# A change to a kernel

A Trainium2 kernel in Tile. Each change is traced through the code before it is run; then its result is given, and at the end why.

## The inputs

From the reference program:

~~~python
D_MODEL = 1024
BATCH = 1
SEQ = 4096
DEPTH = 1
CHUNK = 64
EPS = 1e-6
D_MIX = D_MODEL
A_WIDTH = D_MIX // 4
A_HEADS = 4
A_HEAD_DIM = A_WIDTH // A_HEADS
SGU_BLOCK = 128
B_WIDTH = D_MIX // 4
POOL_WINDOWS = (2, 4, 8, 16)
B_GROUPS = len(POOL_WINDOWS)
B_GROUP_DIM = B_WIDTH // B_GROUPS
C_WIDTH = D_MIX - A_WIDTH - B_WIDTH
C_HEADS = 8
C_HEAD_DIM = C_WIDTH // C_HEADS
CONV_WIDTH = 4
LRU_C = 8.0
SPLIT_SIZES = (A_WIDTH, A_WIDTH, A_WIDTH, B_WIDTH, B_WIDTH, C_WIDTH, C_WIDTH)
D_IN = sum(SPLIT_SIZES)
SPLIT_POINTS = tuple(int(v) for v in np.cumsum(SPLIT_SIZES)[:-1])
kernel_name = 'hybrid_sgu_pool_rglru_parallel_heads'
_drawn_inputs = setup_inputs
def setup_inputs(seed: int = 0) -> dict:
    key = jax.random.key(seed)
    ks = jax.random.split(key, 20)
    f32 = jnp.float32
    x = jax.random.normal(ks[0], (BATCH, SEQ, D_MODEL), f32)
    norm_g = 1.0 + 0.1 * jax.random.normal(ks[1], (DEPTH, D_MODEL), f32)
    w_in = jax.random.normal(ks[2], (DEPTH, D_MODEL, D_IN), f32) * D_MODEL ** -0.5
    sgu_norm_g = 1.0 + 0.1 * jax.random.normal(ks[3], (DEPTH, A_WIDTH), f32)
    sgu_w = jax.random.normal(ks[4], (DEPTH, A_HEADS, SGU_BLOCK, SGU_BLOCK), f32) * SGU_BLOCK ** -0.5
    sgu_b = 1.0 + 0.1 * jax.random.normal(ks[5], (DEPTH, A_HEADS, SGU_BLOCK), f32)
    pool_w = jax.random.normal(ks[6], (DEPTH, B_GROUPS, B_GROUP_DIM, B_GROUP_DIM), f32) * B_GROUP_DIM ** -0.5
    pool_b = 0.02 * jax.random.normal(ks[7], (DEPTH, B_WIDTH), f32)
    pool_scale = 1.0 + 0.1 * jax.random.normal(ks[8], (DEPTH, B_WIDTH), f32)
    conv_w = jax.random.normal(ks[9], (DEPTH, CONV_WIDTH, C_WIDTH), f32) * CONV_WIDTH ** -0.5
    conv_b = 0.02 * jax.random.normal(ks[10], (DEPTH, C_WIDTH), f32)
    lru_wa = jax.random.normal(ks[11], (DEPTH, C_HEADS, C_HEAD_DIM, C_HEAD_DIM), f32) * C_HEAD_DIM ** -0.5
    lru_ba = 0.02 * jax.random.normal(ks[12], (DEPTH, C_WIDTH), f32)
    lru_wx = jax.random.normal(ks[13], (DEPTH, C_HEADS, C_HEAD_DIM, C_HEAD_DIM), f32) * C_HEAD_DIM ** -0.5
    lru_bx = 0.02 * jax.random.normal(ks[14], (DEPTH, C_WIDTH), f32)
    u = jax.random.uniform(ks[15], (DEPTH, C_WIDTH), f32, 0.9, 0.999)
    a0 = u ** (1.0 / LRU_C)
    lru_lambda = jnp.log(a0) - jnp.log1p(-a0)
    branch_norm_g = 1.0 + 0.1 * jax.random.normal(ks[16], (DEPTH, D_MIX), f32)
    w_out = jax.random.normal(ks[17], (DEPTH, D_MIX, D_MODEL), f32) * D_MIX ** -0.5
    final_g = 1.0 + 0.1 * jax.random.normal(ks[18], (D_MODEL,), f32)
    return {'x': x, 'norm_g': norm_g, 'w_in': w_in, 'sgu_norm_g': sgu_norm_g, 'sgu_w': sgu_w,
            'sgu_b': sgu_b, 'pool_w': pool_w, 'pool_b': pool_b, 'pool_scale': pool_scale,
            'conv_w': conv_w, 'conv_b': conv_b, 'lru_wa': lru_wa, 'lru_ba': lru_ba,
            'lru_wx': lru_wx, 'lru_bx': lru_bx, 'lru_lambda': lru_lambda,
            'branch_norm_g': branch_norm_g, 'w_out': w_out, 'final_g': final_g}
def setup_inputs(seed=0):
    import zlib
    import numpy as np
    out = dict(_drawn_inputs(seed))
    spreads = {}
    factors = {'sgu_norm_g': 12.946, 'sgu_b': 10.163, 'pool_b': 7.492, 'lru_ba': 29.703, 'lru_bx': 26.156}
    for name, (base, spread) in spreads.items():
        noise = np.random.default_rng([zlib.crc32(name.encode()), seed]).standard_normal(out[name].shape)
        drawn = base * np.exp(spread * noise) if base else spread * noise
        out[name] = __import__('jax').numpy.asarray(drawn.astype(out[name].dtype))
    for name, factor in factors.items():
        out[name] = (out[name] * factor).astype(out[name].dtype)
    return out
~~~

## The kernel

This version passes the check below. Parts that the changes do not touch are left out, as marked.

~~~python
import math
from contextlib import ExitStack
import concourse.bass as bass
import concourse.tile as tile
from concourse import mybir
from concourse._compat import with_exitstack
from concourse.masks import make_identity
F16 = mybir.dt.float16
F32 = mybir.dt.float32
F32R = mybir.dt.float32r
I32 = mybir.dt.int32
AF = mybir.ActivationFunctionType
ALU = mybir.AluOpType
AX = mybir.AxisListType
P = 128
D = 1024
S = 4096
T = 512
NCH = S // T
KT = D // P
NB = T // P
EPS = 1e-6
WINDOWS = (2, 4, 8, 16)
NG, CW, CB, BA, BX, LAM, PB, PS, BG, INVW, WM, ICNT = 0, 8, 24, 28, 32, 36, 40, 42, 44, 52, 54, 56
SG = ICNT + 32
NPAR = SG + 2
U0, V0, AZ0, BX0, BZ0, CX0, CZ0 = 0, 256, 512, 768, 1024, 1280, 1792
GROUPS = (CX0, V0, U0, CX0 + 256, AZ0, CZ0, BX0, CZ0 + 256, BZ0)
BY_SUM = (V0, U0)
BY_SQUARES = (CZ0, CZ0 + 256, BZ0, AZ0)
GI = {c: i for i, c in enumerate(GROUPS)}
@with_exitstack
def hybrid_kernel(ctx, tc, xT, x, w_in, w_out, par, sgu_wT, sgu_b, pool_w, gates_w, final_g, out):
    nc = tc.nc
    V, A, G, PE = nc.vector, nc.scalar, nc.gpsimd, nc.tensor
    PSUM = bass.MemoryType.PSUM
    cst = ctx.enter_context(tc.tile_pool(name="cst", bufs=1))
    wts = ctx.enter_context(tc.tile_pool(name="wts", bufs=1))
    big = ctx.enter_context(tc.tile_pool(name="big", bufs=2))
    hp = ctx.enter_context(tc.tile_pool(name="hp", bufs=1))
    yp = ctx.enter_context(tc.tile_pool(name="yp", bufs=1))
    zp = ctx.enter_context(tc.tile_pool(name="zp", bufs=8))
    tmp = ctx.enter_context(tc.tile_pool(name="tmp", bufs=2))
    sml = ctx.enter_context(tc.tile_pool(name="sml", bufs=2))
    acc = ctx.enter_context(tc.tile_pool(name="acc", bufs=4, space=PSUM))
    aux = ctx.enter_context(tc.tile_pool(name="aux", bufs=4, space=PSUM))
    drm = ctx.enter_context(tc.tile_pool(name="drm", bufs=4, space=bass.MemoryType.DRAM))
    prm = cst.tile([P, NPAR], F32, name="prm")
    nc.sync.dma_start(out=prm, in_=par)
    def pc(c, n=1):
        return prm[:, c:c + n]
    means = cst.tile([P, 64], F32, name="means")
    G.memset(means[:, 0:32], 1.0 / 512)
    G.memset(means[:, 32:64], 1.0 / 256)
    mhalf = cst.tile([P, 12], F32, name="mhalf")
    V.memset(mhalf, -0.5)
    def exponent(dst, src):
        V.tensor_single_scalar(dst.bitcast(I32), src.bitcast(I32), 0x7F800000, op=ALU.bitwise_and)
    ones = cst.tile([P, P], F32, name="ones")
    V.memset(ones, 1.0)
    ident = cst.tile([P, P], F32, name="ident")
    make_identity(nc, ident)
    def col(name, n=1):
        return cst.tile([P, n], F32, name=name)
    def scr(name, n=1):
        return sml.tile([P, n], F32, name=name, bufs=2 if n < 3 else 1)
    def allmax(dst, src):
        maxima(src)(dst)
    def maxima(src):
        n = src.shape[-1]
        ps_ = aux.tile([P, T], F32, name="aux")
        PE.matmul(ps_[0:n, 0:P], src, ident, start=True, stop=True)
        mx = scr("amx")
        V.tensor_reduce(out=mx[0:n, 0:1], in_=ps_[0:n, 0:P], axis=AX.X, op=ALU.max)
        if n > 1:
            dg = scr("adg", n)
            V.tensor_scalar(out=dg[0:n, :], in0=ident[0:n, 0:n], scalar1=mx[0:n, 0:1], scalar2=None, op0=ALU.mult)
        else:
            dg = mx
        def spread(dst):
            PE.matmul(ps_[:, P:P + n], ones[0:n, :], dg[0:n, 0:n], start=True, stop=True)
            V.tensor_scalar_max(dst, ps_[:, P:P + n], 1e-30)
        return spread
    m = scr("wm")
    V.tensor_reduce(out=m, in_=pc(NG, 8), axis=AX.X, op=ALU.max, apply_absolute_value=True)
    ma = scr("wma")
    allmax(ma, m)
    eg = col("eg")
    exponent(eg, ma)
    ieg = scr("ws")
    V.reciprocal(out=ieg, in_=eg)
    gp = col("gp", 8)
    V.tensor_scalar(out=gp, in0=pc(NG, 8), scalar1=ieg, scalar2=512.0, op0=ALU.mult, op1=ALU.mult)
    WORK = {"t": 2, "th": 2, "a0": 1, "a1": 1, "tr": 1, "ti": 2, "cv": 1, "ext": 1, "ch": 2, "sq": 1, "Rx": 1}
    def work(shape, tag, dt=F32):
        return tmp.tile(shape, dt, name=tag, tag=tag, bufs=WORK[tag])
    def prep_first():
        xs = []
        ms = aux.tile([P, NB], F32, name="aux")
        for k in range(KT):
            xt = zp.tile([P, T], F32, name="hz")
            nc.sync.dma_start(out=xt, in_=xT[k * P:(k + 1) * P, 0:T])
            xs.append(xt)
            sq = work([P, T], ("a0", "a1", "t", "t", "ti", "ti", "a0", "a1")[k])
            A.activation(out=sq, in_=xt, func=AF.Square)
            for b in range(NB):
                PE.matmul(ms[:, b:b + 1], sq[:, b * P:(b + 1) * P], ones[:, 0:1], start=(k == 0 and b == 0), stop=(k == KT - 1 and b == NB - 1))
        load_group(0)
        rs = sml.tile([P, NB], F32, name="xrs")
        V.tensor_scalar(out=rs, in0=ms, scalar1=1.0 / D, scalar2=EPS, op0=ALU.mult, op1=ALU.add)
        G.tensor_tensor(out=rs, in0=rs, in1=mhalf[:, 0:NB], op=ALU.pow)
        rb = work([P, NB, P], "ti")
        R = aux.tile([P, T], F32, name="aux")
        for b in range(NB):
            V.tensor_scalar(out=rb[:, b, :], in0=ones, scalar1=rs[:, b:b + 1], scalar2=None, op0=ALU.mult)
            PE.matmul(R[:, b * P:(b + 1) * P], rb[:, b, :], ident, start=True, stop=True)
        h0 = wts.tile([P, 2, KT, T], F16, name="h0", tag="woh")
        for k, xt in enumerate(xs):
            hh, hl = h0[:, 0, k, :], h0[:, 1, k, :]
            V.scalar_tensor_tensor(out=xt, in0=xt, scalar=gp[:, k:k + 1], in1=R, op0=ALU.mult, op1=ALU.mult)
            behind.append(A.copy(out=hh, in_=xt).ins)
            behind.append((V if k % 2 else G).tensor_tensor(out=hl, in0=xt, in1=hh, op=ALU.subtract).ins)
        del behind[:-3]
        return [(h0[:, 0, k, :], h0[:, 1, k, :]) for k in range(KT)]
    def behind_last():
        return tc.issue_after(next(i for i in reversed(nc.cur_bb.bb.instructions) if i.engine == mybir.EngineType.Activation))
    stats = {}
    def stat_loads(n, bs):
        if n < NCH:
            for b in bs:
                xt = big.tile([P, D], F32, name="big")
                nc.sync.dma_start(out=xt, in_=x[n * T + b * P:n * T + (b + 1) * P, :])
                stats[b] = xt
    def stat_squares(n, bs):
        if n < NCH:
            if 0 in bs:
                stats["s"] = sml.tile([P, NB], F32, name="xssq")
            with behind_last():
                for b in bs:
                    A.activation(out=stats[b], in_=stats[b], func=AF.Square, accum_out=stats["s"][:, b:b + 1])
    def prep_stats(n):
        ssq = stats["s"]
        rs = sml.tile([P, NB], F32, name="xrs")
        V.tensor_scalar(out=rs, in0=ssq, scalar1=1.0 / D, scalar2=EPS, op0=ALU.mult, op1=ALU.add)
        G.tensor_tensor(out=rs, in0=rs, in1=mhalf[:, 0:NB], op=ALU.pow)
        rd = drm.tile([T], F32, name="rxd")
        nc.sync.dma_start(out=rd.rearrange("(b p) -> p b", p=P), in_=rs)
        R = work([P, T], "Rx")
        nc.sync.dma_start(out=R, in_=rd.partition_broadcast(P))
        return R
    hkeep = []
    def prep_h(n, R, ks=range(KT), hs=None):
        if not hkeep:
            for nm in ("hh", "hl"):
                hkeep.append(hp.tile([P, KT, T], F16, name=nm, tag=nm))
        hs = hs or []
# ... lines 157 to 165 left out
    group_dma, spare = {}, []
    wgh, wgl, ev, ev2 = [], [], col("ev", 9), col("ev2", 9)
    def load_group(g):
        open_group(g)()
    def open_group(g):
        c0 = GROUPS[g]
        m4 = sml.tile([P, 4], F32, name="wm4")
        if g == 2:
            spare.append(wts.tile([P, 2, KT, 256], F32, name="spare", tag="wol"))
        if g in (2, 3, 8):
            st = spare[0][:, g % 2, :, :]
        else:
            pool, tag = {0: (yp, "yl"), 1: (yp, "yh"), 4: (hp, "hh"), 5: (hp, "hl"), 6: (yp, "yl"), 7: (yp, "yh")}[g]
            st = pool.tile([P, KT, 256], F32, name=f"st{g}", tag=tag)
        hi = wts.tile([P, KT, 256], F16, name=f"wh{g}")
        for hf in range(2):
            t = st[:, 4 * hf:4 * hf + 4, :]
            group_dma[g] = nc.sync.dma_start(out=t, in_=w_in[hf * 512:(hf + 1) * 512, c0:c0 + 256].rearrange("(k p) c -> p k c", p=P))
            if c0 in BY_SUM:
                A.activation(out=hi[:, 4 * hf:4 * hf + 4, :], in_=t, func=AF.Abs, accum_out=m4[:, hf:hf + 1])
            elif c0 in BY_SQUARES:
                for i in range(2):
                    A.activation(out=hi[:, 4 * hf + 2 * i:4 * hf + 2 * i + 2, :], in_=t[:, 2 * i:2 * i + 2, :], func=AF.Square, accum_out=m4[:, 2 * hf + i:2 * hf + i + 1])
            else:
                V.tensor_reduce(out=m4[:, hf:hf + 1], in_=t, axis=AX.XY, op=ALU.max, apply_absolute_value=True)
        m = scr("wm")
        V.tensor_reduce(out=m, in_=m4[:, 0:4 if c0 in BY_SQUARES else 2], axis=AX.X, op=ALU.max)
        spread = maxima(m)
        lo = wts.tile([P, KT, 256], F16, name=f"wl{g}")
        wgh.append(hi)
        wgl.append(lo)
        def scale():
            ma = scr("wma")
            spread(ma)
            e = scr("we")
            up = 0
            if c0 in BY_SQUARES:
                V.tensor_scalar(out=e.bitcast(I32), in0=ma.bitcast(I32), scalar1=1, scalar2=0x7F800000, op0=ALU.logical_shift_right, op1=ALU.bitwise_and)
                up = 64
            else:
                exponent(e, ma)
            s = scr("ws")
            V.reciprocal(out=s, in_=e)
            V.tensor_scalar_mul(s, s, 2.0 ** (13 - up))
            V.tensor_scalar(out=ev[:, g:g + 1], in0=e, scalar1=eg, scalar2=2.0 ** (up - 22), op0=ALU.mult, op1=ALU.mult)
            V.tensor_scalar_mul(ev2[:, g:g + 1], ev[:, g:g + 1], 0.5)
            for hf in range(2):
                sl = slice(hf * 4, hf * 4 + 4)
                A.mul(out=hi[:, sl, :], in_=st[:, sl, :], mul=s)
                V.scalar_tensor_tensor(out=lo[:, sl, :], in0=st[:, sl, :], scalar=s, in1=hi[:, sl, :], op0=ALU.mult, op1=ALU.subtract)
        return scale
    def evc(c):
        g = GI[c]
        return ev[:, g:g + 1]
    behind = []
    hs = prep_first()
    later = ExitStack()
    for i in behind:
        later.enter_context(tc.issue_after(i))
    load_group(1)
    def stacked_weights(src, hi, lo, e):
        n = src.shape[1]
        w = big.tile([P, n, P], F32, name="gw", tag="big")
        nc.sync.dma_start(out=w, in_=src)
        m = scr("wm")
        V.tensor_reduce(out=m, in_=w, axis=AX.XY, op=ALU.max, apply_absolute_value=True)
        ma = scr("wma")
        allmax(ma, m)
        exponent(e, ma)
        g = scr("ws")
        V.reciprocal(out=g, in_=e)
        V.tensor_scalar_mul(g, g, 2.0 ** 13)
        A.mul(out=w, in_=w, mul=g)
        G.memset(hi, 0.0)
        G.memset(lo, 0.0)
        for q in range(2):
            h = slice(64 * q, 64 * q + 64)
            A.copy(out=hi[h, :, h], in_=w[h, :, h])
            G.tensor_tensor(out=lo[h, :, h], in0=w[h, :, h], in1=hi[h, :, h], op=ALU.subtract)
    cvw, cvb, isc, gsc = col("cvw", 16), col("cvb", 4), col("isc", 2), col("gsc", 2)
    gh = cst.tile([P, 8, P], F16, name="gh")
    gl = cst.tile([P, 8, P], F16, name="gl")
    ge = col("ge")
    stacked_weights(gates_w, gh, gl, ge)
    hb = col("hb", 8)
    V.tensor_scalar_mul(hb, pc(BA, 8), 0.5)
    def conv_scale(q):
        sl = slice(2 * q, 2 * q + 2)
        w8 = cvw[:, 8 * q:8 * q + 8]
        V.tensor_scalar(out=w8, in0=pc(CW + 8 * q, 8), scalar1=evc(CX0 + 256 * q), scalar2=2.0 ** 20, op0=ALU.mult, op1=ALU.mult)
        mc = scr("we", 2)
        V.tensor_reduce(out=mc, in_=w8.rearrange("p (j k) -> p j k", k=4), axis=AX.X, op=ALU.add, apply_absolute_value=True)
        ab = scr("ab", 2)
        V.scalar_tensor_tensor(out=ab, in0=pc(CB + 2 * q, 2), scalar=-1.0, in1=pc(CB + 2 * q, 2), op0=ALU.mult, op1=ALU.max)
        V.scalar_tensor_tensor(out=mc, in0=mc, scalar=2.0 ** 14, in1=ab, op0=ALU.mult, op1=ALU.add)
        mc1 = scr("wm")
        V.tensor_reduce(out=mc1, in_=mc, axis=AX.X, op=ALU.max)
        mc2 = scr("wma")
        allmax(mc2, mc1)
        ic = isc[:, q:q + 1]
        exponent(ic, mc2)
        V.tensor_scalar_mul(ic, ic, 2.0 ** -14)
        sc = scr("ws")
        V.reciprocal(out=sc, in_=ic)
        V.tensor_scalar(out=w8, in0=w8, scalar1=sc, scalar2=None, op0=ALU.mult)
        V.tensor_scalar(out=cvb[:, sl], in0=pc(CB + 2 * q, 2), scalar1=sc, scalar2=None, op0=ALU.mult)
        V.tensor_scalar(out=gsc[:, q:q + 1], in0=ge, scalar1=ic, scalar2=2.0 ** -14, op0=ALU.mult, op1=ALU.mult)
    spt = work([P, 36], "a1")
    nl = spt[:, 0:4]
    V.tensor_scalar_mul(nl, pc(LAM, 4), -1.0)
    na = spt[:, 4:8]
    V.tensor_tensor(out=na, in0=nl, in1=pc(LAM, 4), op=ALU.min)
    eb = spt[:, 8:12]
    V.memset(eb, math.e)
    ex = spt[:, 12:16]
    G.tensor_tensor(out=ex, in0=eb, in1=na, op=ALU.pow)
    den = spt[:, 16:20]
    V.tensor_scalar_add(den, ex, 2.0)
    V.reciprocal(out=den, in_=den)
    ss = spt[:, 20:24]
    V.tensor_tensor(out=ss, in0=ex, in1=den, op=ALU.mult)
    s2_ = spt[:, 24:28]
    V.tensor_tensor(out=s2_, in0=ss, in1=ss, op=ALU.mult)
    at = spt[:, 28:32]
    V.memset(at, 1.0 / 17)
    for k in range(15, 0, -2):
        V.tensor_tensor(out=at, in0=at, in1=s2_, op=ALU.mult)
        V.tensor_scalar_add(at, at, 1.0 / k)
    V.tensor_tensor(out=at, in0=at, in1=ss, op=ALU.mult)
    V.tensor_scalar_max(nl, nl, 0.0)
    sp = spt[:, 32:36]
    V.scalar_tensor_tensor(out=sp, in0=at, scalar=2.0, in1=nl, op0=ALU.mult, op1=ALU.add)
    sp2 = col("sp2", 4)
    V.tensor_scalar_mul(sp2, sp, 2.0)
    spm4 = col("spm4", 4)
    V.tensor_scalar_mul(spm4, sp, -4.0)
    swT = cst.tile([P, 4, P], F32, name="swT")
    nc.sync.dma_start(out=swT, in_=sgu_wT)
    G.memset(swT[64:128, :, 0:64], 0.0)
    sbT = cst.tile([P, 2, P], F32, name="sbT")
    for h in range(4):
        nc.sync.dma_start(out=sbT[64 * (h % 2):64 * (h % 2) + 64, h // 2, :], in_=sgu_b[h, :].partition_broadcast(64))
    ph = cst.tile([P, 2, P], F16, name="ph")
    pl = cst.tile([P, 2, P], F16, name="pl")
    pe = col("pe")
    stacked_weights(pool_w, ph, pl, pe)
    pk = col("pk", 2)
    pb = col("pb", 2)
    V.tensor_tensor(out=pb, in0=pc(PB, 2), in1=pc(PS, 2), op=ALU.mult)
    def pool_scale():
        V.tensor_scalar(out=pk, in0=pc(PS, 2), scalar1=evc(BX0), scalar2=pe, op0=ALU.mult, op1=ALU.mult)
        V.tensor_scalar_mul(pk, pk, 2.0 ** 7)
    later.close()
    om = col("om", 8)
    eo, os_ = col("eo", 8), col("os", 8)
    wout = {}
    def out_extent(k):
        t = big.tile([P, D], F32, name="big")
        nc.sync.dma_start(out=t, in_=w_out[k * P:(k + 1) * P, :])
        A.activation(out=t, in_=t, func=AF.Abs, accum_out=om[:, k:k + 1])
    def load_out(k):
        if k == 0:
            wout["h"] = wts.tile([P, KT, D], F16, name="woh", tag="woh")
            wout["l"] = wts.tile([P, KT, D], F16, name="wol", tag="wol")
        t = big.tile([P, D], F32, name="big")
        nc.sync.dma_start(out=t, in_=w_out[k * P:(k + 1) * P, :])
        A.mul(out=wout["h"][:, k, :], in_=t, mul=os_[:, k:k + 1])
        V.scalar_tensor_tensor(out=wout["l"][:, k, :], in0=t, scalar=os_[:, k:k + 1], in1=wout["h"][:, k, :], op0=ALU.mult, op1=ALU.subtract)
    so, yc = col("so"), col("yc", 8)
    def y_scales():
        V.scalar_tensor_tensor(out=eo, in0=pc(BG, 8), scalar=-1.0, in1=pc(BG, 8), op0=ALU.mult, op1=ALU.max)
        V.tensor_tensor(out=om, in0=om, in1=eo, op=ALU.mult)
        allmax(os_, om)
        exponent(eo, os_)
        V.reciprocal(out=os_, in_=eo)
        V.scalar_tensor_tensor(out=os_, in0=os_, scalar=2.0 ** 13, in1=pc(BG, 8), op0=ALU.mult, op1=ALU.mult)
        evm = scr("wm")
        V.tensor_tensor(out=evm, in0=evc(CZ0), in1=evc(CZ0 + 256), op=ALU.max)
        V.tensor_tensor(out=evm, in0=evm, in1=evc(BZ0), op=ALU.max)
        V.tensor_tensor(out=evm, in0=evm, in1=evc(AZ0), op=ALU.max)
        ievm = scr("wma")
        V.reciprocal(out=ievm, in_=evm)
        eom = scr("ws")
        V.tensor_reduce(out=eom, in_=eo, axis=AX.X, op=ALU.max)
        ieom = scr("we")
        V.reciprocal(out=ieom, in_=eom)
        V.tensor_scalar(out=so, in0=eom, scalar1=evm, scalar2=2.0 ** 10, op0=ALU.mult, op1=ALU.mult)
        V.tensor_scalar(out=yc, in0=eo, scalar1=ieom, scalar2=ievm, op0=ALU.mult, op1=ALU.mult)
        for k in range(KT):
            zc = AZ0 if k < 2 else BZ0 if k < 4 else CZ0 + 256 * ((k - 4) // 2)
            V.tensor_scalar(out=yc[:, k:k + 1], in0=yc[:, k:k + 1], scalar1=evc(zc), scalar2=2.0 ** -24, op0=ALU.mult, op1=ALU.mult)
        for q in range(2):
            V.tensor_scalar(out=yc[:, 4 + 2 * q:6 + 2 * q], in0=yc[:, 4 + 2 * q:6 + 2 * q], scalar1=isc[:, q:q + 1], scalar2=None, op0=ALU.mult)
    fg = cst.tile([P, D], F32, name="fg")
    nc.sync.dma_start(out=fg, in_=final_g.partition_broadcast(P))
    chist = cst.tile([P, 4, 3], F32, name="chist")
    V.memset(chist, 0.0)
    bhist = cst.tile([P, 2, 15], F32, name="bhist")
    V.memset(bhist, 0.0)
    hlast = cst.tile([P, 4], F32, name="hlast")
    V.memset(hlast, 0.0)
    def project(hs, c):
        g, o = GI[c // 256 * 256], c % 256
        p_ = acc.tile([P, T], F32, name="acc")
        i = 0
        for k in range(KT):
            hh, hl = hs[k]
            for w, h in ((wgh, hh), (wgh, hl), (wgl, hh)):
                PE.matmul(p_, w[g][:, k, o:o + P], h, start=(i == 0), stop=(i == 3 * KT - 1))
                i += 1
        return p_
    def per_head(dst, wh, wl, x2):
        xh, xl = x2[:, 0, :], x2[:, 1, :]
        PE.matmul(dst, wh, xh, start=True, stop=False)
        PE.matmul(dst, wl, xh, start=False, stop=False)
        PE.matmul(dst, wh, xl, start=False, stop=True)
    def squares(ts, scale, s, first=True):
        for i, t in enumerate(ts):
            if first and i == 0:
                A.activation(out=s, in_=t, func=AF.Square, scale=scale)
            else:
                q = work([P, T], "th")
                A.activation(out=q, in_=t, func=AF.Square, scale=scale)
                G.tensor_tensor(out=s, in0=s, in1=q, op=ALU.add)
        return s
    def rms_row(ps_, i, s):
        PE.matmul(ps_[32 * i:32 * i + 32, :], means[:, 32 * min(i, 1):32 * min(i, 1) + 32], s, start=True, stop=True)
    def rms_rows(sqs, ps_=None):
        if ps_ is None:
            ps_ = aux.tile([P, T], F32, name="aux")
# ... lines 396 to 398 left out
        A.copy(out=rows, in_=ps_[0:96, :])
        d1 = drm.tile([3, T], F32, name="d1")
        nc.sync.dma_start(out=d1, in_=rows[0:65:32, :])
        q = sml.tile([P, 3, NB], F32, name="q")
        nc.sync.dma_start(out=q, in_=d1.rearrange("r (p b) -> p r b", b=NB))
        V.tensor_scalar(out=q, in0=q, scalar1=EPS, scalar2=None, op0=ALU.add)
        G.tensor_tensor(out=q, in0=q, in1=mhalf.rearrange("p (r b) -> p r b", b=NB), op=ALU.pow)
        d2 = drm.tile([3, T], F32, name="d2")
        nc.sync.dma_start(out=d2.rearrange("r (p b) -> p r b", b=NB), in_=q)
        Rs = []
        for i in range(3):
            R = work([P, T], "ti")
# ... lines 411 to 413 left out
    def scale_y(z, k, R):
        V.scalar_tensor_tensor(out=z, in0=z, scalar=yc[:, k:k + 1], in1=R, op0=ALU.mult, op1=ALU.mult)
    held = {}
    def gated(y):
        th, y = held.pop(y.tensor.name)
        V.tensor_tensor(out=y, in0=y, in1=th, op=ALU.mult)
    def gate(hs, c, y, hold=None):
        p_ = project(hs, c)
        g = GI[c // 256 * 256]
        th = work([P, T], "th")
        A.activation(out=th, in_=p_, func=AF.Tanh, scale=ev2[:, g:g + 1])
        V.scalar_tensor_tensor(out=th, in0=th, scalar=1.0, in1=p_, op0=ALU.add, op1=ALU.mult)
        held[y.tensor.name] = th, y
        if hold:
            hold()
        else:
            gated(y)
    def halves(v):
        x2 = work([P, 2, T], "ch", F16)
        A.copy(out=x2[:, 0, :], in_=v)
        G.tensor_tensor(out=x2[:, 1, :], in0=v, in1=x2[:, 0, :], op=ALU.subtract)
        return x2
    def c_conv(hs, j, scale):
        p_ = project(hs, CX0 + P * j)
        if scale:
            conv_scale(j // 2)
        ext = work([P, T + 16], "ext")
        V.tensor_copy(out=ext[:, 0:3], in_=chist[:, j, :])
        A.mul(out=ext[:, 3:T + 3], in_=p_, mul=2.0 ** -20)
        V.tensor_copy(out=chist[:, j, :], in_=ext[:, T:T + 3])
        cv = work([P, T], "cv")
        V.tensor_scalar(out=cv, in0=ext[:, 0:T], scalar1=cvw[:, 4 * j:4 * j + 1], scalar2=cvb[:, j:j + 1], op0=ALU.mult, op1=ALU.add)
        for k in range(1, 4):
            V.scalar_tensor_tensor(out=cv, in0=ext[:, k:k + T], scalar=cvw[:, 4 * j + k:4 * j + k + 1], in1=cv, op0=ALU.mult, op1=ALU.add)
        return cv, halves(cv)
    def c_gates(j, conv, p2):
        cv, x2 = conv
        pr = aux.tile([P, T], F32, name="aux")
        per_head(pr, gh[:, j, :], gl[:, j, :], x2)
        pi = aux.tile([P, T], F32, name="aux")
        per_head(pi, gh[:, 4 + j, :], gl[:, 4 + j, :], x2)
        r_, i_, a_ = p2[:, j % 2, :], work([P, T], "ti"), work([P, T + 16], f"a{j % 2}")
        a_ = a_[:, 0:T]
        gq = gsc[:, j // 2:j // 2 + 1]
        A.activation(out=r_, in_=pr, func=AF.Tanh, scale=gq, bias=hb[:, j:j + 1])
        A.activation(out=i_, in_=pi, func=AF.Tanh, scale=gq, bias=hb[:, 4 + j:5 + j])
        A.activation(out=a_, in_=r_, func=AF.Exp, scale=spm4[:, j:j + 1], bias=spm4[:, j:j + 1])
        A.activation(out=r_, in_=r_, func=AF.Tanh, scale=sp2[:, j:j + 1], bias=sp2[:, j:j + 1])
        V.scalar_tensor_tensor(out=i_, in0=i_, scalar=1.0, in1=cv, op0=ALU.add, op1=ALU.mult)
        V.scalar_tensor_tensor(out=a_, in0=a_, scalar=1.0, in1=r_, op0=ALU.add, op1=ALU.mult)
        G.tensor_scalar(out=a_, in0=a_, scalar1=-1.0, scalar2=1.0, op0=ALU.mult, op1=ALU.add)
        V.scalar_tensor_tensor(out=i_, in0=a_, scalar=1.0, in1=i_, op0=ALU.add, op1=ALU.mult)
        return a_, i_
    def c_scan(jj, parts, p2):
        A.activation(out=p2, in_=p2, func=AF.Sqrt, scale=0.25)
        hcs = []
        for i, (a_, q_) in enumerate(parts):
            j = 2 * jj + i
            V.tensor_tensor(out=q_, in0=q_, in1=p2[:, i, :], op=ALU.mult)
            h = zp.tile([P, T], F32, name="hz")
            V.tensor_tensor_scan(out=h, data0=a_, data1=q_, initial=hlast[:, j:j + 1], op0=ALU.mult, op1=ALU.add)
            V.tensor_copy(out=hlast[:, j:j + 1], in_=h[:, T - 1:T])
            hcs.append(h)
        return hcs
    H = 15
    def b_window(n, hs, j):
        p_ = project(hs, BX0 + P * j)
        bx = work([P, T + 16], "ext")
        V.tensor_copy(out=bx[:, 0:H], in_=bhist[:, j, :])
        A.mul(out=bx[:, H:T + H], in_=p_, mul=2.0 ** -20)
        V.tensor_copy(out=bhist[:, j, :], in_=bx[:, T:T + H])
# ... lines 485 to 495 left out
        if n == 0:
            head = sml.tile([P, 16], F32, name="head", bufs=1)
            V.tensor_tensor(out=head, in0=s[:, H:H + 16], in1=pc(ICNT + 16 * j, 16), op=ALU.mult)
            V.tensor_tensor(out=head, in0=head, in1=bx[:, H:H + 16], op=ALU.subtract)
        pf = bx[:, H:T + H]
        V.scalar_tensor_tensor(out=pf, in0=s[:, H:T + H], scalar=pc(INVW + j), in1=pf, op0=ALU.mult, op1=ALU.subtract)
        if n == 0:
            V.tensor_copy(out=pf[:, 0:16], in_=head)
        return halves(pf)
    def b_mix(j, parts):
        py = aux.tile([P, T], F32, name="aux")
        per_head(py, ph[:, j, :], pl[:, j, :], parts)
        y = zp.tile([P, T], F32, name="hz")
        A.activation(out=y, in_=py, func=AF.Identity, scale=pk[:, j:j + 1], bias=pb[:, j:j + 1])
        return y
    def a_values(n, hs, b2):
        g = GI[V0]
        ssq = sml.tile([P, 2], F32, name="vssq")
        p_ = acc.tile([P, 2, 256], F32, name="acc")
        vn = work([P, 2, 256], "th")
        for b1 in range(2):
            b = 2 * b2 + b1
            i = 0
            for k in range(KT):
                hh, hl = hs[k]
                for h, w in ((hh, wgh), (hl, wgh), (hh, wgl)):
                    PE.matmul(p_[:, b1, :], h[:, b * P:(b + 1) * P], w[g][:, k, :], start=(i == 0), stop=(i == 3 * KT - 1))
                    i += 1
        for b1 in range(2):
            A.activation(out=vn[:, b1, :], in_=p_[:, b1, :], func=AF.Square, scale=evc(V0), accum_out=ssq[:, b1:b1 + 1])
        V.tensor_scalar(out=ssq, in0=ssq, scalar1=1.0 / 256, scalar2=EPS, op0=ALU.mult, op1=ALU.add)
        G.tensor_tensor(out=ssq, in0=ssq, in1=mhalf[:, 0:2], op=ALU.pow)
        V.tensor_scalar(out=ssq, in0=ssq, scalar1=evc(V0), scalar2=None, op0=ALU.mult)
        for b1 in range(2):
            V.tensor_scalar(out=vn[:, b1, :], in0=p_[:, b1, :], scalar1=ssq[:, b1:b1 + 1], scalar2=None, op0=ALU.mult)
        return vn
    def a_mix(vn, j):
        ps_ = aux.tile([P, NB, P], F32, name="aux")
        for b in range(NB):
            for q in range(2):
                h = 2 * j + q
                PE.matmul(ps_[64 * q:64 * q + 64, b, :], vn[b // 2][:, b % 2, 64 * h:64 * h + 64], swT[:, h, :], start=True, stop=True)
        y = zp.tile([P, T], F32, name="hz")
        V.scalar_tensor_tensor(out=y.rearrange("p (b t) -> p b t", b=NB), in0=ps_, scalar=pc(SG + j), in1=sbT[:, j, :].unsqueeze(1).broadcast_to([P, NB, P]), op0=ALU.mult, op1=ALU.add)
        return y
    def a_gate(p_, y):
        V.scalar_tensor_tensor(out=y, in0=p_, scalar=evc(U0), in1=y, op0=ALU.mult, op1=ALU.mult)
    def scaled(zs, Rc, Rb, Ra):
# ... lines 544 to 546 left out
    rx = {}
    def mix(n, hs, prev):
        opened = []
        def weights(g, f=None):
            if n == 0:
                if opened:
                    opened.pop()()
                if f:
                    f()
                if g is not None:
                    opened.append(open_group(g))
        zs, y = prev if prev else (None, None)
        def parts(*ks):
            if n:
                for k in ks:
                    ypart(zs, y, k)
        def extents(*ks):
            if n == 0:
                with behind_last(), tc.issue_after(group_dma[8].ins):
                    for k in ks:
                        out_extent(k)
        def outs(*ks):
            if n == 1:
                with behind_last():
                    for k in ks:
                        load_out(k)
        c0 = c_conv(hs, 0, n == 0)
        if n > 1:
            y = ytiles(False)
            parts(4, 5)
        v0 = a_values(n, hs, 0)
        if n == 1:
            y_scales()
            scaled(zs[0], *zs[1])
            zs, y = zs[0], ytiles(False)
            parts(4, 5)
        weights(2)
        v1 = a_values(n, hs, 1)
        weights(3)
        p2 = work([P, 2, T], "tr")
        t0 = c_gates(0, c0, p2)
        outs(0, 1)
        parts(6, 7)
        c1 = c_conv(hs, 1, False)
        weights(4)
        a_u0 = project(hs, U0)
        parts(2, 3)
        ya = [a_mix((v0, v1), 0), a_mix((v0, v1), 1)]
        a_gate(a_u0, ya[0])
        parts(0, 1)
        c2 = c_conv(hs, 2, n == 0)
        t1 = c_gates(1, c1, p2)
        outs(2, 3)
        weights(5)
        a_gate(project(hs, U0 + P), ya[1])
        hc = c_scan(0, (t0, t1), p2)
        sqc = squares(hc, isc[:, 0:1], work([P, T], "sq"))
        sqa = squares(ya, 1.0, work([P, T], "Rx"))
        c3 = c_conv(hs, 3, False)
        weights(6)
        p2 = work([P, 2, T], "tr")
        t2 = c_gates(2, c2, p2)
        outs(4, 5)
        gate(hs, AZ0, ya[0])
        outs(6, 7)
        weights(7)
        gate(hs, AZ0 + P, ya[1])
        ps_ = aux.tile([P, T], F32, name="aux")
        rms_row(ps_, 2, sqa)
        gate(hs, CZ0, hc[0])
        weights(8)
        nxt = None
        late = tc.issue_after(group_dma[8].ins) if n == 0 else ExitStack()
        with late:
            stat_loads(n + 1, (0, 1))
        stat_squares(n + 1, (0, 1))
        t3 = c_gates(3, c3, p2)
        late = tc.issue_after(group_dma[8].ins) if n == 0 else ExitStack()
        with late:
            stat_loads(n + 1, (2, 3))
        gate(hs, CZ0 + P, hc[1])
        stat_squares(n + 1, (2, 3))
        if n + 1 < NCH:
            rx[n + 1] = prep_stats(n + 1)
        weights(None, pool_scale)
        hc += c_scan(1, (t2, t3), p2)
        squares(hc[2:], isc[:, 1:2], sqc, first=False)
        b0 = b_window(n, hs, 0)
        b1 = b_window(n, hs, 1)
        if n == 0:
            with tc.issue_after(group_dma[8].ins):
                nxt = prep_h(1, rx[1])
        gate(hs, CZ0 + 2 * P, hc[2])
        extents(0, 1)
        gate(hs, CZ0 + 3 * P, hc[3])
        extents(2, 3)
        yb = [b_mix(0, b0)]
        gate(hs, BZ0, yb[0], hold=lambda: yb.append(b_mix(1, b1)))
        sqb = squares(yb, 1.0, work([P, T + 16], "a1")[:, 0:T])
        gated(yb[0])
        extents(4, 5)
        gate(hs, BZ0 + P, yb[1])
        extents(6, 7)
        zs = ya + yb + hc
# ... lines 651 to 665 left out
    YORDER = (4, 5, 6, 7, 2, 3, 0, 1)
    def ytiles(last):
        if last:
            return [[t[:, k, :] for k in range(KT)] for t in hkeep]
        ts = [yp.tile([P, KT, T], F16, name=nm, tag=nm) for nm in ("yh", "yl")]
        return [[t[:, k, :] for k in range(KT)] for t in ts]
    def ypart(zs, y, k):
        A.copy(out=y[0][k], in_=zs[k])
        G.tensor_tensor(out=y[1][k], in0=zs[k], in1=y[0][k], op=ALU.subtract)
    def output(n, ys, blocks=range(NB)):
        taken = []
        for b in blocks:
            rows = slice(n * T + b * P, n * T + (b + 1) * P)
            xt = big.tile([P, D], F32, name="big")
            nc.sync.dma_start(out=xt, in_=x[rows, :])
            ssq = sml.tile([P, 2], F32, name="ossq")
            for c in range(2):
                po = acc.tile([P, 512], F32, name="out", tag="acc")
                i = 0
                yh, yl = ys
                for k in (4, 5, 6, 7, 2, 3, 0, 1):
                    for y, w in ((yh, wout["h"]), (yl, wout["h"]), (yh, wout["l"])):
                        PE.matmul(po, y[k][:, b * P:(b + 1) * P], w[:, k, c * 512:(c + 1) * 512], start=(i == 0), stop=(i == 3 * KT - 1))
                        i += 1
                xc = xt[:, c * 512:(c + 1) * 512]
                taken.append(V.scalar_tensor_tensor(out=xc, in0=po, scalar=so, in1=xc, op0=ALU.mult, op1=ALU.add))
                junk = work([P, T], "ch", F16)
                A.activation(out=junk, in_=xc, func=AF.Square, accum_out=ssq[:, c:c + 1])
            rs = sml.tile([P, 1], F32, name="ors")
            V.tensor_scalar(out=rs, in0=ssq[:, 0:1], scalar1=ssq[:, 1:2], scalar2=1.0 / D, op0=ALU.add, op1=ALU.mult)
            V.tensor_scalar(out=rs, in0=rs, scalar1=EPS, scalar2=None, op0=ALU.add)
            G.tensor_tensor(out=rs, in0=rs, in1=mhalf[:, 0:1], op=ALU.pow)
            for c in range(2):
                cs = slice(c * 512, (c + 1) * 512)
                V.scalar_tensor_tensor(out=xt[:, cs], in0=xt[:, cs], scalar=rs, in1=fg[:, cs], op0=ALU.mult, op1=ALU.mult)
                if n == NCH - 1 and b == NB - 1:
                    nc.sync.dma_start(out=out[rows, cs], in_=xt[:, cs])
            if n < NCH - 1 or b < NB - 1:
                nc.sync.dma_start(out=out[rows, :], in_=xt)
        return taken
    prev = None
    with tc.manual_schedule(engines={mybir.EngineType.PE}):
        for n in range(NCH):
            prev, hs = mix(n, hs, prev)
        output(NCH - 1, prev[1])
def kernel(x, norm_g, w_in, sgu_norm_g, sgu_w, sgu_b, pool_w, pool_b, pool_scale, conv_w, conv_b,
           lru_wa, lru_ba, lru_wx, lru_bx, lru_lambda, branch_norm_g, w_out, final_g):
    import numpy as np
# ... lines 714 to 716 left out
    def cols(a):
        return np.asarray(a).reshape(-1, P).T
    invw = np.zeros((P, 2), f)
    icnt = np.zeros((P, 32), f)
    for g, w in enumerate(WINDOWS):
        rows = slice(64 * (g % 2), 64 * (g % 2) + 64)
        invw[rows, g // 2] = 1.0 / w
        for t in range(16):
# ... lines 725 to 748 left out
    args = [nc.dram_tensor(k, a.shape, mybir.dt.from_np(a.dtype), kind="ExternalInput").ap() for k, a in arrays.items()]
    args.append(nc.dram_tensor("out_0", (S, D), F32, kind="ExternalOutput").ap())
# ... lines 751 to 755 left out
~~~

## The check

Each version is built for the chip and then run in the instruction-level simulator with its race detector on. The run must end, and the outputs must be finite and agree with the reference within bounds. A version can fail by a data race, a semaphore race, a deadlock, NaN or inf, wrong values, a read of memory that it has not written, or a refusal by the build. The simulator fills memory that was never written with NaN and refuses most reads of bytes that still belong to an earlier tile. Tile gives a tile its slot at its first write; tiles of one tag take their slots in the order in which the code first writes them, while other ready work may be reordered; a deadlock over slots is found when the kernel is built. The race detector takes semaphore waits and drains, with what follows from them, as order. Queue order serves between TensorE's matmuls and transposes, except in the row-tile case below; on another engine it does not order a compute instruction's write after an earlier compute instruction's read, whatever the distance. It also counts as data races, when nothing orders them, two engines on one PSUM bank and 32-partition quadrant, reads included; two matmuls from different row tiles of one tiling mode into one bank and quadrant; and two Pool instructions in which different Q7 cores both read or both write the same 16 partitions, the cores being counted from each operand's start partition. A wait on an engine's compute instruction covers its earlier compute instructions. Most reads of SBUF or PSUM bytes last written under another tensor's name are refused, padding included.

## Change 1, to the kernel above

~~~diff
--- before.py
+++ after.py
@@ -27,7 +27,7 @@
 U0, V0, AZ0, BX0, BZ0, CX0, CZ0 = 0, 256, 512, 768, 1024, 1280, 1792
 GROUPS = (CX0, V0, U0, CX0 + 256, AZ0, CZ0, BX0, CZ0 + 256, BZ0)
 BY_SUM = (V0, U0)
-BY_SQUARES = (CZ0, CZ0 + 256, BZ0, AZ0)
+BY_SQUARES = (CX0, CZ0, CZ0 + 256, BZ0, AZ0)
 GI = {c: i for i, c in enumerate(GROUPS)}
 @with_exitstack
 def hybrid_kernel(ctx, tc, xT, x, w_in, w_out, par, sgu_wT, sgu_b, pool_w, gates_w, final_g, out):
@@ -95,20 +95,23 @@
     def work(shape, tag, dt=F32):
         return tmp.tile(shape, dt, name=tag, tag=tag, bufs=WORK[tag])
     def prep_first():
-        xs = []
-        ms = aux.tile([P, NB], F32, name="aux")
+        xs, sums = [], []
         for k in range(KT):
             xt = zp.tile([P, T], F32, name="hz")
             nc.sync.dma_start(out=xt, in_=xT[k * P:(k + 1) * P, 0:T])
             xs.append(xt)
-            sq = work([P, T], ("a0", "a1", "t", "t", "ti", "ti", "a0", "a1")[k])
+            sq = work([P, T], ("a0", "t", "t", "ti", "ti", "a1", "t", "t")[k])
             A.activation(out=sq, in_=xt, func=AF.Square)
-            for b in range(NB):
-                PE.matmul(ms[:, b:b + 1], sq[:, b * P:(b + 1) * P], ones[:, 0:1], start=(k == 0 and b == 0), stop=(k == KT - 1 and b == NB - 1))
-        load_group(0)
+            sums.append(sq)
+            if k:
+                V.tensor_tensor(out=sums[0], in0=sums[0], in1=sq, op=ALU.add)
+        ms = aux.tile([P, NB], F32, name="aux")
+        for b in range(NB):
+            PE.matmul(ms[:, b:b + 1], sums[0][:, b * P:(b + 1) * P], ones[:, 0:1], start=True, stop=True)
         rs = sml.tile([P, NB], F32, name="xrs")
         V.tensor_scalar(out=rs, in0=ms, scalar1=1.0 / D, scalar2=EPS, op0=ALU.mult, op1=ALU.add)
         G.tensor_tensor(out=rs, in0=rs, in1=mhalf[:, 0:NB], op=ALU.pow)
+        open_group(0)()
         rb = work([P, NB, P], "ti")
         R = aux.tile([P, T], F32, name="aux")
         for b in range(NB):
@@ -119,7 +122,7 @@
             hh, hl = h0[:, 0, k, :], h0[:, 1, k, :]
             V.scalar_tensor_tensor(out=xt, in0=xt, scalar=gp[:, k:k + 1], in1=R, op0=ALU.mult, op1=ALU.mult)
             behind.append(A.copy(out=hh, in_=xt).ins)
-            behind.append((V if k % 2 else G).tensor_tensor(out=hl, in0=xt, in1=hh, op=ALU.subtract).ins)
+            behind.append((V if k > 4 else G).tensor_tensor(out=hl, in0=xt, in1=hh, op=ALU.subtract).ins)
         del behind[:-3]
         return [(h0[:, 0, k, :], h0[:, 1, k, :]) for k in range(KT)]
     def behind_last():
@@ -218,35 +221,37 @@
         g = GI[c]
         return ev[:, g:g + 1]
     behind = []
+    ctx.enter_context(tc.manual_schedule(engines={mybir.EngineType.PE}))
     hs = prep_first()
     later = ExitStack()
     for i in behind:
         later.enter_context(tc.issue_after(i))
-    load_group(1)
     def stacked_weights(src, hi, lo, e):
         n = src.shape[1]
         w = big.tile([P, n, P], F32, name="gw", tag="big")
         nc.sync.dma_start(out=w, in_=src)
         m = scr("wm")
         V.tensor_reduce(out=m, in_=w, axis=AX.XY, op=ALU.max, apply_absolute_value=True)
-        ma = scr("wma")
-        allmax(ma, m)
-        exponent(e, ma)
-        g = scr("ws")
-        V.reciprocal(out=g, in_=e)
-        V.tensor_scalar_mul(g, g, 2.0 ** 13)
-        A.mul(out=w, in_=w, mul=g)
-        G.memset(hi, 0.0)
-        G.memset(lo, 0.0)
-        for q in range(2):
-            h = slice(64 * q, 64 * q + 64)
-            A.copy(out=hi[h, :, h], in_=w[h, :, h])
-            G.tensor_tensor(out=lo[h, :, h], in0=w[h, :, h], in1=hi[h, :, h], op=ALU.subtract)
+        spread = maxima(m)
+        def finish():
+            ma = scr("wma")
+            spread(ma)
+            exponent(e, ma)
+            g = scr("ws")
+            V.reciprocal(out=g, in_=e)
+            V.tensor_scalar_mul(g, g, 2.0 ** 13)
+            A.mul(out=w, in_=w, mul=g)
+            G.memset(hi, 0.0)
+            G.memset(lo, 0.0)
+            for q in range(2):
+                h = slice(64 * q, 64 * q + 64)
+                A.copy(out=hi[h, :, h], in_=w[h, :, h])
+                G.tensor_tensor(out=lo[h, :, h], in0=w[h, :, h], in1=hi[h, :, h], op=ALU.subtract)
+        return finish
     cvw, cvb, isc, gsc = col("cvw", 16), col("cvb", 4), col("isc", 2), col("gsc", 2)
     gh = cst.tile([P, 8, P], F16, name="gh")
     gl = cst.tile([P, 8, P], F16, name="gl")
     ge = col("ge")
-    stacked_weights(gates_w, gh, gl, ge)
     hb = col("hb", 8)
     V.tensor_scalar_mul(hb, pc(BA, 8), 0.5)
     def conv_scale(q):
@@ -260,45 +265,48 @@
         V.scalar_tensor_tensor(out=mc, in0=mc, scalar=2.0 ** 14, in1=ab, op0=ALU.mult, op1=ALU.add)
         mc1 = scr("wm")
         V.tensor_reduce(out=mc1, in_=mc, axis=AX.X, op=ALU.max)
-        mc2 = scr("wma")
-        allmax(mc2, mc1)
-        ic = isc[:, q:q + 1]
-        exponent(ic, mc2)
-        V.tensor_scalar_mul(ic, ic, 2.0 ** -14)
-        sc = scr("ws")
-        V.reciprocal(out=sc, in_=ic)
-        V.tensor_scalar(out=w8, in0=w8, scalar1=sc, scalar2=None, op0=ALU.mult)
-        V.tensor_scalar(out=cvb[:, sl], in0=pc(CB + 2 * q, 2), scalar1=sc, scalar2=None, op0=ALU.mult)
-        V.tensor_scalar(out=gsc[:, q:q + 1], in0=ge, scalar1=ic, scalar2=2.0 ** -14, op0=ALU.mult, op1=ALU.mult)
-    spt = work([P, 36], "a1")
-    nl = spt[:, 0:4]
-    V.tensor_scalar_mul(nl, pc(LAM, 4), -1.0)
-    na = spt[:, 4:8]
-    V.tensor_tensor(out=na, in0=nl, in1=pc(LAM, 4), op=ALU.min)
-    eb = spt[:, 8:12]
-    V.memset(eb, math.e)
-    ex = spt[:, 12:16]
-    G.tensor_tensor(out=ex, in0=eb, in1=na, op=ALU.pow)
-    den = spt[:, 16:20]
-    V.tensor_scalar_add(den, ex, 2.0)
-    V.reciprocal(out=den, in_=den)
-    ss = spt[:, 20:24]
-    V.tensor_tensor(out=ss, in0=ex, in1=den, op=ALU.mult)
-    s2_ = spt[:, 24:28]
-    V.tensor_tensor(out=s2_, in0=ss, in1=ss, op=ALU.mult)
-    at = spt[:, 28:32]
-    V.memset(at, 1.0 / 17)
-    for k in range(15, 0, -2):
-        V.tensor_tensor(out=at, in0=at, in1=s2_, op=ALU.mult)
-        V.tensor_scalar_add(at, at, 1.0 / k)
-    V.tensor_tensor(out=at, in0=at, in1=ss, op=ALU.mult)
-    V.tensor_scalar_max(nl, nl, 0.0)
-    sp = spt[:, 32:36]
-    V.scalar_tensor_tensor(out=sp, in0=at, scalar=2.0, in1=nl, op0=ALU.mult, op1=ALU.add)
-    sp2 = col("sp2", 4)
-    V.tensor_scalar_mul(sp2, sp, 2.0)
-    spm4 = col("spm4", 4)
-    V.tensor_scalar_mul(spm4, sp, -4.0)
+        spread = maxima(mc1)
+        def finish():
+            mc2 = scr("wma")
+            spread(mc2)
+            ic = isc[:, q:q + 1]
+            exponent(ic, mc2)
+            V.tensor_scalar_mul(ic, ic, 2.0 ** -14)
+            sc = scr("ws")
+            V.reciprocal(out=sc, in_=ic)
+            V.tensor_scalar(out=w8, in0=w8, scalar1=sc, scalar2=None, op0=ALU.mult)
+            V.tensor_scalar(out=cvb[:, sl], in0=pc(CB + 2 * q, 2), scalar1=sc, scalar2=None, op0=ALU.mult)
+            V.tensor_scalar(out=gsc[:, q:q + 1], in0=ge, scalar1=ic, scalar2=2.0 ** -14, op0=ALU.mult, op1=ALU.mult)
+        return finish
+    sp2, spm4 = col("sp2", 4), col("spm4", 4)
+    def decay():
+        spt = work([P, 36], "a1")
+        nl = spt[:, 0:4]
+        V.tensor_scalar_mul(nl, pc(LAM, 4), -1.0)
+        na = spt[:, 4:8]
+        V.tensor_tensor(out=na, in0=nl, in1=pc(LAM, 4), op=ALU.min)
+        eb = spt[:, 8:12]
+        V.memset(eb, math.e)
+        ex = spt[:, 12:16]
+        G.tensor_tensor(out=ex, in0=eb, in1=na, op=ALU.pow)
+        den = spt[:, 16:20]
+        V.tensor_scalar_add(den, ex, 2.0)
+        V.reciprocal(out=den, in_=den)
+        ss = spt[:, 20:24]
+        V.tensor_tensor(out=ss, in0=ex, in1=den, op=ALU.mult)
+        s2_ = spt[:, 24:28]
+        V.tensor_tensor(out=s2_, in0=ss, in1=ss, op=ALU.mult)
+        at = spt[:, 28:32]
+        V.memset(at, 1.0 / 17)
+        for k in range(15, 0, -2):
+            V.tensor_tensor(out=at, in0=at, in1=s2_, op=ALU.mult)
+            V.tensor_scalar_add(at, at, 1.0 / k)
+        V.tensor_tensor(out=at, in0=at, in1=ss, op=ALU.mult)
+        V.tensor_scalar_max(nl, nl, 0.0)
+        sp = spt[:, 32:36]
+        V.scalar_tensor_tensor(out=sp, in0=at, scalar=2.0, in1=nl, op0=ALU.mult, op1=ALU.add)
+        V.tensor_scalar_mul(sp2, sp, 2.0)
+        V.tensor_scalar_mul(spm4, sp, -4.0)
     swT = cst.tile([P, 4, P], F32, name="swT")
     nc.sync.dma_start(out=swT, in_=sgu_wT)
     G.memset(swT[64:128, :, 0:64], 0.0)
@@ -308,7 +316,6 @@
     ph = cst.tile([P, 2, P], F16, name="ph")
     pl = cst.tile([P, 2, P], F16, name="pl")
     pe = col("pe")
-    stacked_weights(pool_w, ph, pl, pe)
     pk = col("pk", 2)
     pb = col("pb", 2)
     V.tensor_tensor(out=pb, in0=pc(PB, 2), in1=pc(PS, 2), op=ALU.mult)
@@ -364,21 +371,25 @@
     V.memset(bhist, 0.0)
     hlast = cst.tile([P, 4], F32, name="hlast")
     V.memset(hlast, 0.0)
-    def project(hs, c):
+    def project(hs, c, mid=None, low_last=False):
         g, o = GI[c // 256 * 256], c % 256
         p_ = acc.tile([P, T], F32, name="acc")
-        i = 0
-        for k in range(KT):
-            hh, hl = hs[k]
-            for w, h in ((wgh, hh), (wgh, hl), (wgl, hh)):
-                PE.matmul(p_, w[g][:, k, o:o + P], h, start=(i == 0), stop=(i == 3 * KT - 1))
-                i += 1
+        if low_last:
+            order = [(w, 0, k) for k in range(KT) for w in (wgh, wgl)] + [(wgh, 1, k) for k in range(KT)]
+        else:
+            order = [(w, h, k) for k in range(KT) for w, h in ((wgh, 0), (wgh, 1), (wgl, 0))]
+        for i, (w, h, k) in enumerate(order):
+            if i == 6 and mid:
+                mid()
+            PE.matmul(p_, w[g][:, k, o:o + P], hs[k][h], start=(i == 0), stop=(i == len(order) - 1))
         return p_
-    def per_head(dst, wh, wl, x2):
+    def per_head(x2, *dsts):
         xh, xl = x2[:, 0, :], x2[:, 1, :]
-        PE.matmul(dst, wh, xh, start=True, stop=False)
-        PE.matmul(dst, wl, xh, start=False, stop=False)
-        PE.matmul(dst, wh, xl, start=False, stop=True)
+        for dst, wh, wl in dsts:
+            PE.matmul(dst, wh, xh, start=True, stop=False)
+            PE.matmul(dst, wl, xh, start=False, stop=False)
+        for dst, wh, wl in dsts:
+            PE.matmul(dst, wh, xl, start=False, stop=True)
     def squares(ts, scale, s, first=True):
         for i, t in enumerate(ts):
             if first and i == 0:
@@ -433,10 +444,7 @@
         A.copy(out=x2[:, 0, :], in_=v)
         G.tensor_tensor(out=x2[:, 1, :], in0=v, in1=x2[:, 0, :], op=ALU.subtract)
         return x2
-    def c_conv(hs, j, scale):
-        p_ = project(hs, CX0 + P * j)
-        if scale:
-            conv_scale(j // 2)
+    def c_conv(p_, j):
         ext = work([P, T + 16], "ext")
         V.tensor_copy(out=ext[:, 0:3], in_=chist[:, j, :])
         A.mul(out=ext[:, 3:T + 3], in_=p_, mul=2.0 ** -20)
@@ -449,9 +457,8 @@
     def c_gates(j, conv, p2):
         cv, x2 = conv
         pr = aux.tile([P, T], F32, name="aux")
-        per_head(pr, gh[:, j, :], gl[:, j, :], x2)
         pi = aux.tile([P, T], F32, name="aux")
-        per_head(pi, gh[:, 4 + j, :], gl[:, 4 + j, :], x2)
+        per_head(x2, (pr, gh[:, j, :], gl[:, j, :]), (pi, gh[:, 4 + j, :], gl[:, 4 + j, :]))
         r_, i_, a_ = p2[:, j % 2, :], work([P, T], "ti"), work([P, T + 16], f"a{j % 2}")
         a_ = a_[:, 0:T]
         gq = gsc[:, j // 2:j // 2 + 1]
@@ -504,7 +511,7 @@
         return halves(pf)
     def b_mix(j, parts):
         py = aux.tile([P, T], F32, name="aux")
-        per_head(py, ph[:, j, :], pl[:, j, :], parts)
+        per_head(parts, (py, ph[:, j, :], pl[:, j, :]))
         y = zp.tile([P, T], F32, name="hz")
         A.activation(out=y, in_=py, func=AF.Identity, scale=pk[:, j:j + 1], bias=pb[:, j:j + 1])
         return y
@@ -570,7 +577,16 @@
                 with behind_last():
                     for k in ks:
                         load_out(k)
-        c0 = c_conv(hs, 0, n == 0)
+        def some(*fs):
+            return lambda: [f() for f in fs]
+        if n:
+            c0 = c_conv(project(hs, CX0), 0)
+        else:
+            a_c0 = project(hs, CX0, low_last=True)
+            fs = some(open_group(1), conv_scale(0), stacked_weights(gates_w, gh, gl, ge))
+            a_c1 = project(hs, CX0 + P, fs)
+            c0 = c_conv(a_c0, 0)
+            decay()
         if n > 1:
             y = ytiles(False)
             parts(4, 5)
@@ -583,26 +599,35 @@
         weights(2)
         v1 = a_values(n, hs, 1)
         weights(3)
+        if n == 0:
+            fp = stacked_weights(pool_w, ph, pl, pe)
         p2 = work([P, 2, T], "tr")
         t0 = c_gates(0, c0, p2)
         outs(0, 1)
         parts(6, 7)
-        c1 = c_conv(hs, 1, False)
+        c1 = c_conv(project(hs, CX0 + P) if n else a_c1, 1)
         weights(4)
+        if n == 0:
+            fp()
         a_u0 = project(hs, U0)
         parts(2, 3)
         ya = [a_mix((v0, v1), 0), a_mix((v0, v1), 1)]
         a_gate(a_u0, ya[0])
         parts(0, 1)
-        c2 = c_conv(hs, 2, n == 0)
+        a_c2 = project(hs, CX0 + 256)
+        if n == 0:
+            fs = conv_scale(1)
         t1 = c_gates(1, c1, p2)
+        if n == 0:
+            fs()
+        c2 = c_conv(a_c2, 2)
         outs(2, 3)
         weights(5)
         a_gate(project(hs, U0 + P), ya[1])
         hc = c_scan(0, (t0, t1), p2)
         sqc = squares(hc, isc[:, 0:1], work([P, T], "sq"))
         sqa = squares(ya, 1.0, work([P, T], "Rx"))
-        c3 = c_conv(hs, 3, False)
+        c3 = c_conv(project(hs, CX0 + 384), 3)
         weights(6)
         p2 = work([P, 2, T], "tr")
         t2 = c_gates(2, c2, p2)
@@ -704,10 +729,9 @@
                 nc.sync.dma_start(out=out[rows, :], in_=xt)
         return taken
     prev = None
-    with tc.manual_schedule(engines={mybir.EngineType.PE}):
-        for n in range(NCH):
-            prev, hs = mix(n, hs, prev)
-        output(NCH - 1, prev[1])
+    for n in range(NCH):
+        prev, hs = mix(n, hs, prev)
+    output(NCH - 1, prev[1])
 def kernel(x, norm_g, w_in, sgu_norm_g, sgu_w, sgu_b, pool_w, pool_b, pool_scale, conv_w, conv_b,
            lru_wa, lru_ba, lru_wx, lru_bx, lru_lambda, branch_norm_g, w_out, final_g):
     import numpy as np
~~~

### Trace

1. Diff hunks in order.
   - `BY_SQUARES` gains CX0, so group 0 is measured by squares (four `m4` columns, `up = 64`).
   - `prep_first` sums squares on VectorE into `sums[0]` (tag a0) over new tags, uses four single matmuls into `ms`, and moves `open_group(0)()` after the pow.
   - The subtract engine split becomes `k > 4`.
   - PE `manual_schedule` now begins before `prep_first`; `load_group(1)` is removed there.
   - `stacked_weights` and `conv_scale` are split into an opening part and a returned `finish`; the early calls for gates and pool go.
   - The softplus block becomes `decay()`.
   - `project` gains `mid` and `low_last`; `per_head` is reordered over several destinations.
   - `c_conv` takes a finished PSUM tile.
   - `mix` places the opened and finished parts anew for n == 0.
   - The closing `with` is dropped.

2. Is the exponent of group 0 right? The sum over 512 weights of std 1/32 is about 0.5. The shift-and-mask halves the biased exponent, giving a value near 2^(e/2 - 64). `2.0 ** (up - 22)` and `2.0 ** (13 - up)` undo the 64 in `ev` and `s`. The root of the sum bounds every weight and lies below 4e, so `hi` stays under 4 * 8192 = 32768, inside fp16. `m4[:, 0:4 if c0 in BY_SQUARES else 2]` reads the four columns that are written. Closed.

3. Does `sums[0]` survive the loop? k=0 takes a0, k=1,2 t,t, k=3,4 ti,ti, k=5 a1, k=6,7 t,t again. At k=6 the first t slot was released by the add of k=1, which precedes it. Tag a0 is taken once, so `sums[0]` stays until the four matmuls. `rb` is the third ti and waits for the k=3 add. No cycle.

4. Do the `start=True` matmuls in one bank spoil each other? The Trainium skill's PSUM page says that `first_mm` clears bits of the bank and not data. Each of the four columns gets one matmul and none accumulates, so columns 0..2 keep their values after column 3.

5. Does fixing the PE order early make a slot cycle in `aux` (4 slots)? Order: eg's `allmax` 1, `ms` 2, group 0's maxima 3, R 4, then in mix group 1's maxima 5, `conv_scale(0)` 6, gates 7. Slots 1, 2 and 3 are released before 5, 6 and 7 by VectorE reads that depend on earlier PE work only. R may stay in the fourth slot. Later, open group 3, `fp`, `pr`, `pi` make exactly four, and `weights(4)` spreads group 3 before it opens group 4. Open group 4, `conv_scale(1)`, `pr`, `pi` make four again. No wait points backwards.

6. Tag amx has 2 slots, and three `maxima` are open at once in mix: group 1, conv, gates. Does the third block for ever? Its `V.tensor_reduce` waits for the first `mx`, freed by `spread` 1 on PE. PE's path to that is the gates maxima matmul (which writes `ps_`, not `mx`), six project matmuls and the spread; none needs the third `mx`. VectorE is not in the manual schedule, so its other ready work may go ahead. It closes on the printed dependencies, with less room than before.

7. Acc slots: `a_c0`, `a_c1`, v0, v1 fill four; `a_u0` needs one back, and `a_c0` is read by `c_conv(a_c0, 0)` earlier in the code. `a_c2` needs one more, and `a_c1` is read by `c_conv(..., 1)` before `a_u0`. Good.

8. `project` with `low_last`: 16 terms of (wgh, wgl) against high h, then 8 of wgh against low h, 24 in all; the other order is the old one. `stop` falls at 23 and `mid` runs at i == 6. Both new `per_head` chains keep start first and stop last, and `pr` and `pi` are different aux tiles, hence different banks. Good.

9. Who writes each tile before its first moved read? `cvw` and `isc` are written in `conv_scale(0)` and its finish, before `c_conv(a_c0, 0)`. `sp2` and `spm4` are written by `decay()` before `c_gates(0, ...)`. `gh` and `gl` are written in gates `finish`, before `per_head`. `ph`, `pl` and `pe` are written by `fp()`, before `pool_scale` and `b_mix`.

10. And `ge`? It is read in conv's `finish`: `V.tensor_scalar(out=gsc[:, q:q + 1], in0=ge, scalar1=ic, ...)`. It is written only by `exponent(e, ma)` in the gates `finish`, with e = `ge`. Before the change `stacked_weights(gates_w, gh, gl, ge)` ran whole, long before `conv_scale`. Now the list is `some(open_group(1), conv_scale(0), stacked_weights(gates_w, gh, gl, ge))`, and `some` is `[f() for f in fs]`, left to right: group 1's scale, then conv's finish, then gates' finish.

11. Could the opening part of `stacked_weights` have written `ge`? Before `return finish` it allocates `w`, issues the DMA, reduces into `m`, and calls `maxima(m)`; `e` does not appear. `col("ge")` only makes the tile, with no memset. The listed gaps hold nothing executed before this point that names `ge` in the printed calls: `prep_first`, `open_group`, `project` and `maxima` are printed and none touches it.

12. Can dependency tracking turn the order round? Tile follows the traced order: the read is traced first, so the later write to `ge` is a write after that read. The first trip (n = 0, q = 0) therefore reads a tile with no earlier write, on every schedule. For q = 1 the order is right, as gates `finish` has run by then. If the read went ahead, `gsc[:, 0]` would hold the NaN fill, and the `Tanh` scale of heads j = 0 and 1 would carry it on.

13. Weighing. Steps 2 to 9 close; step 6 is the tightest of them. Step 10 is certain and is met early, before any gate is computed. It should show as a read of memory never written, whether at build, where `ge` has no slot yet at its first access, or in the simulator. NaN further on would be its consequence. Forecast: failure by a read of unwritten `ge`.

Verdict before the run: it reads memory that it has not written, or goes out of bounds (chance of passing: 4 in 100).

### Result

The version read memory that it had not written, or went out of bounds.

~~~text
RuntimeError: Attempt to read data for sbuf tensor ge_238 (id: 53) accessed memory that's uninitialized
~~~

## Trying a fix

Step 10 found it: `ge_238` (id 53) in the message is the tile `ge`, read by conv's `finish` ahead of its only write. A repair can run the gates' `finish` first. Swapping the two arguments of `some` does that, and `conv_scale(1)` runs late enough already.

~~~diff
--- before.py
+++ after.py
@@ -584,5 +584,5 @@
         else:
             a_c0 = project(hs, CX0, low_last=True)
-            fs = some(open_group(1), conv_scale(0), stacked_weights(gates_w, gh, gl, ge))
+            fs = some(open_group(1), stacked_weights(gates_w, gh, gl, ge), conv_scale(0))
             a_c1 = project(hs, CX0 + P, fs)
             c0 = c_conv(a_c0, 0)
~~~

The gates' `finish` now writes `ge` before conv's reads it. Three `maxima` stay open: four `aux` slots hold them with `R`, and the third `amx` tile, now conv's, waits only for group 1's spread, which needs nothing of conv's reduction. The `wm` tiles are freed by the maxima matmuls. The remaining risk is a fault elsewhere in the large change, such as a race or a slot conflict, that the unwritten read hid. Chance of passing: 84 in 100.

The patched version passed the check.

The run confirms that gates `finish` has to come before conv's, and the patch cures the fault; the patched version was not run on a chip. It changes only the order of the two parts: conv's maxima matmul and its `finish` now stand behind the gates' ones. In the forecast, "needs nothing of conv's reduction" holds for the reduction into `mx`; through PE order, group 1's spread does wait for the one into `mc1`.

## Why change 1 failed

The deciding rule, shown by the message, is that most reads of a tile's bytes before they are written are refused, this one included; Tile keeps a traced read ahead of a later traced write. Before the change, the whole of `stacked_weights(gates_w, ...)` ran ahead of `mix`.

By the code a chip would be harmed too: `gsc[:, 0:1]`, formed from leftover SBUF bytes, would scale the `Tanh` calls of `c_gates` on `pr` and `pi` for j = 0 and 1. That is not run.

The trace in hindsight. The forecast of a read of unwritten `ge` was right. Step 10 decided it; step 11 ruled out an earlier writer and step 12 a reordering.

Step 9 holds for the tiles that it names; it leaves out `ge`, which step 10 takes up. Step 12 is loose in one point: it calls j = 0 and 1 heads, but each j is a 128-row tile of two 64-wide heads, so four heads are hit.

Step 13 left open whether the build or the simulator would refuse; the message is about a read of uninitialized data, and NaN did not surface first. The patched version keeps three `maxima` open, with conv's now third, and passed, so the doubt of step 6 ends without a deadlock in that order.

To carry over. When a function is split into an opening part and a deferred `finish`, list what each `finish` writes and reads, and check that the list which calls them runs every writer before its readers, for small scale tiles such as `ge` as well.
